# A change to a kernel

A Trainium2 kernel in raw Bass. Each change is traced through the code before it is run; then its result is given, and at the end why.

## The inputs

From the reference program:

~~~python
D_MODEL = 1024
BATCH = 1
SEQ = 1024
DEPTH = 1
DEC_BATCH = 1
DEC_SEQ = 32
PAST_LEN = 128
CHUNK = 64
D_MIX = D_MODEL
W_A = D_MIX // 2
W_B = D_MIX - W_A
LRU_BLOCKS = 8
LRU_BW = W_A // LRU_BLOCKS
CONV_W = 4
LRU_C = 8.0
H_B = 4
DK = W_B // H_B
DV = W_B // H_B
N_ADA = 6
PEER_HEADS = 8
N_KEYS = 128
N_EXPERTS = N_KEYS * N_KEYS
D_QUERY = 256
PEER_TOPK = 16
PEER_BLOCK = 128
EPS = 1e-6
OFF_XA = 0
OFF_GA = OFF_XA + W_A
OFF_Q = OFF_GA + W_A
OFF_K = OFF_Q + W_B
OFF_V = OFF_K + W_B
OFF_O = OFF_V + W_B
OFF_I = OFF_O + W_B
OFF_F = OFF_I + H_B
N_IN = OFF_F + H_B
kernel_name = 'hybrid_rglru_mlstm_peer_stream'
~~~

The reference program's inputs, by name, type and shape:

~~~text
x_prompt: float32 [1, 1024, 1024]
x_sample: float32 [1, 32, 1024]
c_prompt: float32 [1, 1024]
c_sample: float32 [1, 1024]
state_lru_h: float32 [1, 1, 512]
state_lru_conv: float32 [1, 1, 3, 512]
state_mlstm_C: float32 [1, 1, 4, 128, 128]
state_mlstm_n: float32 [1, 1, 4, 128]
state_mlstm_m: float32 [1, 1, 4]
norm1_w: float32 [1, 1024]
ada_w: float32 [1, 1024, 6144]
ada_b: float32 [1, 6144]
w_in: float32 [1, 1024, 3080]
b_in: float32 [1, 3080]
conv_w: float32 [1, 4, 512]
conv_b: float32 [1, 512]
lru_wr: float32 [1, 8, 64, 64]
lru_br: float32 [1, 512]
lru_wi: float32 [1, 8, 64, 64]
lru_bi: float32 [1, 512]
lru_lambda: float32 [1, 512]
mlstm_norm_w: float32 [1, 512]
w_out: float32 [1, 1024, 1024]
norm2_w: float32 [1, 1024]
peer_wq: float32 [1, 1024, 2048]
peer_k1: float32 [1, 128, 128]
peer_k2: float32 [1, 128, 128]
peer_u: float32 [1, 16384, 1024]
peer_v: float32 [1, 16384, 1024]
final_norm_w: float32 [1024]
~~~

## The kernel

This version passes the check below. Parts that the changes do not touch are left out, as marked.

~~~python
from contextlib import ExitStack
import concourse.bass as bass
from concourse import mybir
F32 = mybir.dt.float32
BF16 = mybir.dt.bfloat16
I32 = mybir.dt.int32
U32 = mybir.dt.uint32
ALU = mybir.AluOpType
ACT = mybir.ActivationFunctionType
AXX = mybir.AxisListType.X
P = 128
D = 1024
KD = D // P
SEQ, DEC = 1024, 32
T = SEQ + DEC
NT = SEQ // P + 1
# ... lines 17 to 19 left out
PAD = CONV_W - 1
LRU_C = 8.0
H_B = 4
DK = P
N_IN = 2 * W_A + 4 * W_B + 2 * H_B
HEADS, TOPK = 8, 16
GROUPS = P // DEC
S_STEPS = HEADS // GROUPS
TILE_SLOTS = HEADS * TOPK
RING = 8
N_SLOTS = (NT - 1) * TILE_SLOTS + S_STEPS * TOPK
DQ = 256
# ... lines 32 to 37 stand in the diff
NEG = -1.0e30
NEG_MAX = -3.0e38
S_AT = 5
K_ROUTE, K_GATE, K_W, K_FIN = 13, 2, 3, 3
# ... lines 42 to 44 left out
OUTS = [(1, SEQ, D), (1, DEC, D), (1, 1, W_A), (1, 1, PAD, W_A), (1, 1, H_B, DK, DK), (1, 1, H_B, DK),
        (1, 1, H_B), (1, 1, W_A), (1, 1, PAD, W_A), (1, 1, H_B, DK, DK), (1, 1, H_B, DK), (1, 1, H_B)]
def rows(t):
    return P if t < NT - 1 else DEC
# ... lines 49 to 51 left out
def build(nc, A, outs):
    with ExitStack() as ctx:
# ... lines 54 to 57 left out
        mod_dram = nc.dram_tensor("mod_dram", (2, 6 * D), F32, kind="Internal").ap()
        top_dram = nc.dram_tensor("top_dram", (H_B, T), F32, kind="Internal").ap()
        x1_dram = nc.dram_tensor("x1_dram", (T, D), F32, kind="Internal").ap()
        r_hT = sb("r_hT", [P, KD * T])
        r_qk = sb("r_qk", [P, NT * D])
        r_vo = sb("r_vo", [P, NT * (4 * 129 + 512)])
        r_yT = sb("r_yT", [P, KD * T])
        r_w = sb("r_w", [P, 12288])
        r_wq = sb("r_wq", [P, 4 * 516])
        ident = sb("ident", [P, P])
        ones = sb("ones", [P, P])
# ... lines 69 to 77 left out
        r_qs = sb("r_qs", [P, HEADS * DEC])
        hT = r_hT[:, :].rearrange("p (k t) -> p k t", k=KD)
        xin = r_vo[:, 0:NT * D].rearrange("p (t d) -> p t d", t=NT)
        ada = [a.rearrange("p (k n) -> p k n", k=KD) for a in (
            r_w[:, 0:4096], r_w[:, 4096:8192], r_w[:, 8192:12288], r_qk[:, 4096:8192])]
        ada_half = [r_w[:, 8192 + i * 2048:10240 + i * 2048].rearrange("p (k n) -> p k n", k=4) for i in range(2)]
# ... lines 84 to 91 stand in the diff
        yT = r_yT[:, :].rearrange("p (k t) -> p k t", k=KD)
        lru = [r_vo[:, i * XL:(i + 1) * XL] for i in range(8)] + [r_yT[:, 4 * T + i * XL:4 * T + (i + 1) * XL] for i in range(3)]
        xpad, ga, uu = lru[0:2], lru[2:4], lru[4:6]
        rr, ii, aa, dd, pp = lru[6], lru[7], lru[8], lru[9], lru[10]
        wv = r_w[:, 4096:8192].rearrange("p (k n) -> p k n", k=KD)
        wo = r_w[:, 8192:12288].rearrange("p (k n) -> p k n", k=KD)
        vext = r_vo[:, 0:NT * 516].rearrange("p (t h e) -> p t h e", t=NT, h=H_B)
        og = r_vo[:, NT * 516:NT * 1028].rearrange("p (t n) -> p t n", t=NT)
        ra = [r_yT[0:8, (4 + i) * T:(5 + i) * T] for i in range(4)]
        zif, fro, aro, mro = ra[0], ra[1][0:H_B], ra[2][0:H_B], ra[3][0:H_B]
        top_b = r_yT[:, 4 * T:8 * T].rearrange("p (h t) -> p h t", h=H_B)
        wst, nmr, wkr = (r_w[0:H_B, i * T:(i + 1) * T] for i in range(3))
# ... lines 104 to 106 left out
        yTB = [r_hT[:, a:a + 512].rearrange("p (h t) -> p h t", h=H_B) for a in (7360, 2592)]
        kwj = r_hT[:, 512:640]
        g1p, sh2b, a2b = hT[:, 3:5, 484:996], hT[:, 5:7, 484:996], r_wr[:, :]
        cst = r_wq[:, :].rearrange("p (b h e) -> p b h e", b=4, h=H_B)
        wout = r_w[:, 4096:12288].rearrange("p (c k n) -> p c k n", c=2, k=KD)
        xr = r_w[:, 0:3072].rearrange("p (s d) -> p s d", s=3)
        g1s = r_w[:, 3072:4096].rearrange("p (c n) -> p c n", c=2)
        h2 = r_qk[:, :].rearrange("p (t d) -> p t d", t=NT)
        wq_half = [r[:, 0:8192].rearrange("p (h k n) -> p h k n", h=4, k=KD) for r in (r_vo, r_hT)]
# ... lines 116 to 118 left out
        h2T = r_wq[:, 0:2 * D].rearrange("p (b k c) -> p b k c", b=2, k=KD)
# ... lines 120 to 139 left out
        g2b, fwb = r_wr[:, :], r_vo[:, 8192:8192 + D]
        h2Ts = r_hT[:, 8192:8192 + KD * DEC].rearrange("p (k c) -> p k c", k=KD)
        qs = [r_yT[:, 4096:4096 + HEADS * DEC], r_qs[:, :]]
        g2s = h2[0:DEC, 0, :]
        fdump = udump[0]
        at = [0]
        def col(n):
            at[0] += n
            return prm[:, at[0] - n:at[0]]
# ... lines 149 to 151 left out
        bif = col(1)
# ... lines 153 to 157 left out
        wif = col(64).rearrange("p (k n) -> p k n", k=KD)
# ... lines 159 to 173 left out
        wcr = col(NT)
        wcd = col(36).rearrange("p (c h) -> p c h", c=NT)
        wcb = col(36).rearrange("p (c h) -> p c h", c=NT)
# ... lines 177 to 183 stand in the diff
        nc8 = lt2
        assert at[0] <= 552, at[0]
        ra2 = sb("colsx", [P, NT * 16])
        colT = ra2[:, :].rearrange("p (t a h) -> p t a h", t=NT, a=4)
        nwb = r_wq[:, 3 * 516:3 * 516 + W_B]
        bvo = r_wr[:, :].rearrange("p (n w) -> p n w", n=2)
        ps = ctx.enter_context(nc.psum_tensor("ps", [P, 8, 512], F32))
# ... lines 191 to 194 left out
        half_ld, half_done, late_ld = ([sem(f"{n}{i}") for i in range(2)] for n in ("half_ld", "half_done", "late_ld"))
        ada_mm, mod_ev = sem("ada_mm"), sem("mod_ev")
        mod_st = [sem(f"mod_st{i}") for i in range(2)]
# ... lines 198 to 201 left out
        vo_ld, wout_ld = [sem("v_ld"), sem("o_ld")], [sem(f"wout_ld{c}") for c in range(2)]
        n2_ld = [sem(f"n2_ld{i}") for i in range(2)]
        z_mm, z_ev, lg_mm, lg_ev = (sem(n) for n in ("z_mm", "z_ev", "lg_mm", "lg_ev"))
# ... lines 205 to 213 left out
        h_rt, y_ready, y_tr, y_ev = sem("h_rt"), sem("y_ready"), sem("y_tr"), sem("y_ev")
        top_done, top_st, top_ld, d_cut, og_t = (sem(n) for n in ("top_done", "top_st", "top_ld", "d_cut", "og_t"))
        bc_ld, bcp_ld, o_ev = sem("bc_ld"), sem("bcp_ld"), sem("o_ev")
        xr_ld = [sem(f"xr_ld{i}") for i in range(3)]
        x1_st = [sem(f"x1_st{i}") for i in range(3)]
        o_mm, x1_ready, x1_sq, x1_rt, h2_ready, h2_tr, h2_ev = (sem(n) for n in (
            "o_mm", "x1_ready", "x1_sq", "x1_rt", "h2_ready", "h2_tr", "h2_ev"))
# ... lines 221 to 244 left out
            def link(self, ins):
                self.mark(ins)
                self.need()
# ... lines 248 to 257 left out
        def each_tile(eng, tile):
# ... lines 259 to 262 left out
            tile(NT - 2, 1, P, DEC)
            tile(NT - 1, 0, DEC, None)
# ... lines 265 to 268 left out
        x_rows = [A["x_prompt"][0, t * P:(t + 1) * P, :] for t in range(NT - 1)] + [A["x_sample"][0]]
# ... lines 270 to 276 left out
        VO = 51
        units = [(i, n) for i in range(NT - 2) for n in range(2)] + [(i, n) for n in range(2) for i in (NT - 2, NT - 1)]
        vo_bank = [(3, 6, 7, 2)[j % 4] for j in range(14)] + [7, 6, 7, 6]
        def evicted(i, n):
            return VO + units.index((i, n)) + 1
# ... lines 282 to 286 left out
        def _(sp):
            sp.dma_start(prm[:, 0:N_PRM], A["params"]).then_inc(ld_prm, 16)
            bias_rows = A["ada_b"][0].rearrange("(b n) -> b n", b=12)
            for b in range(4):
                sp.dma_start(ada[b], A["ada_w"][b].rearrange("p (k n) -> p k n", k=KD)).then_inc(ada_ld[b], 16)
# ... lines 292 to 294 left out
                if b == 0:
                    sp.dma_start(abias, bias_rows[0:4].partition_broadcast(2)).then_inc(ld_ab, 16)
            def load_z(i):
                if i < 8:
                    sp.wait_ge(ada_mm, 1 + i // 4)
                else:
# ... lines 301 to 306 stand in the diff
                    if b == 4:
                        sp.wait_ge(ada_mm, 3)
                    else:
                        sp.wait_ge(half_done[i], b - 4)
# ... lines 311 to 321 stand in the diff
            load_z(8)
            load_z(9)
            load_ada(5)
# ... lines 325 to 335 left out
            for n, dst in ((1, wo), (0, wv)):
# ... lines 337 to 339 left out
                else:
                    sp.wait_ge(z_mm, 48)
                sp.dma_start(dst, A["w_vo"][n].rearrange("p (k n) -> p k n", k=KD)).then_inc(vo_ld[n], 16)
            for c in range(2):
                sp.wait_ge(z_mm, VO + 16 + 2 * c)
                sp.dma_start(wout[:, c], A["w_out"][c].rearrange("p (k n) -> p k n", k=KD)).then_inc(wout_ld[c], 16)
            def load_wq(h):
                sp.dma_start(wqs[h], A["peer_wq"][h].rearrange("p (k n) -> p k n", k=KD)).then_inc(wq_ld[h], 16)
# ... lines 348 to 360 left out
            sp.wait_ge(o_mm, 2 * NT)
# ... lines 362 to 364 left out
            sp.dma_start(g2b, mod_dram[0, 5 * D:6 * D].partition_broadcast(P)).then_inc(g2_ld, 16)
            sp.dma_start(fwb, A["final_norm_w"].partition_broadcast(P)).then_inc(g2_ld, 16)
            for s in range(3):
                sp.wait_ge(x1_st[s], 48)
            x1_t = x1_dram[0:SEQ].rearrange("(t p) d -> t p d", p=P)
            y_t = outs[0][0].rearrange("(t p) d -> t p d", p=P)
            def finish(t, r, src, dst):
                sp.dma_start(x1s[0:r], src).then_inc(x1_ld, 16)
                sp.wait_ge(y_out, t + 1)
                sp.dma_start(dst, h2[0:r, t, :]).then_inc(y_st, 16)
# ... lines 375 to 378 left out
            sp.dma_start(g2s, mod_dram[1, 5 * D:6 * D].partition_broadcast(DEC)).then_inc(g2_ld, 16)
            finish(NT - 2, P, x1_t[NT - 2], y_t[NT - 2])
            finish(NT - 1, DEC, x1_dram[SEQ:T], outs[1][0])
            sp.wait_ge(y_st, 16 * NT)
        @block.gpsimd
        def _(pool):
            ch = Chain(pool, pool_step)
            for m, v in ((ident[:, :], 0.0), (seleye[:, :, :], 0.0), (ones[:, :], 1.0), (ssq, 1.0), (ssqh, 1.0), (ssq2, 1.0)):
# ... lines 387 to 392 left out
                           allow_small_or_imprecise_dtypes=True).then_inc(consts, 1)
            pool.dma_start(kTt[:, :, :], A["peer_kT"]).then_inc(kt_ld, 16)
            pool.dma_start(r_wr[:, :], A["lru_wri"]).then_inc(ld_wri, 16)
# ... lines 396 to 404 stand in the diff
            pool.dma_start(fro, zif[H_B:2 * H_B, :]).then_inc(f_ld, 16)
            pool.dma_start(cst[:, 2, :, 0:DK], A["state_mlstm_C"][0, 0].rearrange("h k v -> k h v")).then_inc(st_ld, 16)
            pool.dma_start(cst[:, 2, :, DK:DK + 1], A["state_mlstm_n"][0, 0].rearrange("h (k j) -> k h j", j=1),
                           allow_slow_non_contiguous=True).then_inc(st_ld, 16)
            def store(dst, src):
                n_out[0] += 16
                pool.dma_start(dst, src, allow_slow_non_contiguous=True).then_inc(out_st, 16)
# ... lines 412 to 421 left out
            def mod_rows(dst, c, s, n, done):
                src = mod_dram[s, c * D:(c + 1) * D].partition_broadcast(n)
                pool.dma_start(dst[0:n], src if dst is a2b else src.rearrange("p (c n) -> p c n", c=2)).then_inc(done, 16)
            def store_state(s, b):
                store(outs[4 + 5 * s][0, 0].rearrange("h k v -> k h v"), cst[:, b, :, 0:DK])
                store(outs[5 + 5 * s][0, 0].rearrange("h (k j) -> k h j", j=1), cst[:, b, :, DK:DK + 1])
# ... lines 428 to 433 left out
            pool.dma_start(top_b, top_dram[:, :].partition_broadcast(P)).then_inc(top_ld, 16)
# ... lines 435 to 440 left out
            cut_future(1)
            pool.wait_ge(c_upd, 1)
            store_state(1, 1)
# ... lines 444 to 450 stand in the diff
            cut_future(3)
            store_x1(0)
            cut_future(4)
            pool.wait_ge(h2_ready, 1)
            mod_rows(a2b, 4, 0, P, bcp_ld)
            mod_rows(sh2b, 3, 0, P, bcp_ld)
# ... lines 457 to 464 left out
            pool.wait_ge(o_mm, 2 * NT)
            table = A["peer_uv"]
# ... lines 467 to 486 left out
        def _(pe):
            def ada_block(b):
                pe.wait_ge(ada_ld[b], 16)
                if b >= 2:
                    pe.wait_ge(mod_ev, b - 1)
                out = ps[0:2, b % 2, :]
                for k in range(KD):
                    m = nc.tensor.matmul(out, csil[:, :, k], ada[b][:, k, :], start=k == 0, stop=k == KD - 1)
                m.then_inc(ada_mm, 1)
# ... lines 496 to 503 stand in the diff
            for b in range(4):
                ada_block(b)
            pe.wait_ge(mod_ev, 4)
# ... lines 507 to 521 left out
            unit = [0]
            def z_bank():
                u = unit[0]
                unit[0] += 1
                if u >= 4:
                    pe.wait_ge(z_ev, u - 3)
                return u % 4
            gunit = [0]
            nblk = 0
            for b in lb:
                if b[0] == "G":
# ... lines 533 to 536 left out
                    for w in (wrd, wid):
                        for g in range(3):
                            if gunit[0] >= 3:
                                pe.wait_ge(lg_ev, gunit[0] - 2)
# ... lines 541 to 547 left out
                for g, (c0, n) in enumerate(ZG):
# ... lines 549 to 553 left out
                    bank = z_bank()
                    for k in range(KD):
                        m = nc.tensor.matmul(ps[:, bank, 0:n], wblk[:, nblk % 8, k, :], hT[:, k, c0:c0 + n],
                                             start=k == 0, stop=k == KD - 1)
                    m.then_inc(z_mm, 1)
                nblk += 1
# ... lines 560 to 571 stand in the diff
                pe.wait_ge(lg_ev, 24)
                for t in range(NT):
                    r = rows(t)
                    for a, row in enumerate((wst, nmr, wkr, aro)):
                        nc.tensor.transpose(ps[0:r, 4, (t * 4 + a) * 4:(t * 4 + a) * 4 + 4], row[:, t * P:t * P + r],
                                            ident[0:H_B, 0:H_B])
                nc.tensor.matmul(ps[:, 4, 160:196], ones[0:H_B, :], wcd[0:H_B], start=True, stop=True).then_inc(row_tr, 1)
            def value_gate(j):
                i, n = units[j]
                t, bank = ORDER[i], vo_bank[j]
                r, w = rows(t), (wv, wo)[n]
                prior = [p for p in range(j) if vo_bank[p] == bank]
                if prior:
                    pe.wait_ge(z_ev, VO + prior[-1] + 1)
                elif bank == 7:
                    pe.wait_ge(mod_ev, 12)
                elif bank == 6:
                    pe.wait_ge(lg_ev, 24)
# ... lines 590 to 596 stand in the diff
                m.then_inc(z_mm, 1)
# ... lines 598 to 604 stand in the diff
                r = rows(t)
                if i >= 1:
                    pe.wait_ge(p_ready, i)
# ... lines 608 to 610 left out
            def products(i):
# ... lines 612 to 621 left out
                for h in range(H_B):
                    dst = ps[:, 5, h * 129:h * 129 + 129] if h < 3 else ps[:, 4, 258:387]
                    m = nc.tensor.matmul(dst, kw[0:r, h, :], vext[0:r, t, h, :], start=True, stop=True)
                m.then_inc(c_mm, 1)
            def heads(i):
# ... lines 627 to 631 left out
                else:
                    pe.wait_ge(z_ev, VO + 14)
                pe.wait_ge(p_ready, i + 1)
                for h in range(H_B):
                    dst = ps[0:r, 2, h * 129:h * 129 + 129] if h < 3 else ps[0:r, 3, 0:129]
                    m = nc.tensor.matmul(dst, prob[i % 2][0:r, h, 0:r], vext[0:r, t, h, :], start=True, stop=True)
# ... lines 638 to 641 left out
                src = t % 2 if t < NT - 1 else 2
                for h in range(H_B):
                    dst = ps[0:r, 3, 129 + h * 129:258 + h * 129] if h < 2 else ps[0:r, 4, (h - 2) * 129:(h - 1) * 129]
                    m = nc.tensor.matmul(dst, qk[:, t, 0, h, 0:r], cst[:, src, h, :], start=True, stop=True)
                m.then_inc(i_mm, 1)
            def turn_y(i):
# ... lines 648 to 650 left out
                if i >= 1:
                    pe.wait_ge(y_ev, i)
                for j in range(4):
                    m = nc.tensor.transpose(ps[:, 1, j * P:j * P + r], og[0:r, t, j * P:(j + 1) * P], ident[0:r, 0:r])
                m.then_inc(y_tr, 1)
            def project(i, c):
# ... lines 657 to 664 stand in the diff
                    pe.wait_ge(o_ev, 2 * i - 1 + c)
                for k in range(KD):
                    y = yT[:, k, t * P:t * P + r] if k < 4 else yTB[i % 2][:, k - 4, 0:r]
                    m = nc.tensor.matmul(ps[0:r, bank, :], y, wout[:, c, k, :],
                                         start=k == 0, stop=k == KD - 1)
                m.then_inc(o_mm, 1)
            turn_keys(0)
            products(0)
# ... lines 673 to 681 stand in the diff
                if i >= 2:
                    project(i - 2, 1)
                else:
                    value_gate(15 + 2 * i)
# ... lines 686 to 688 left out
            def turn(t, j, r):
# ... lines 690 to 692 left out
                for k in range(4):
                    m = nc.tensor.transpose(ps[:, 7, k * P:k * P + r],
                                            h2[0:r, t, (4 * j + k) * P:(4 * j + k + 1) * P], ident[0:r, 0:r])
                m.then_inc(h2_tr, 1)
            def turn_sample():
                pe.wait_ge(h2_ev, 2)
                pe.wait_ge(h2_ready, 1)
                for k in range(KD):
                    m = nc.tensor.transpose(ps[:, 7, k * DEC:(k + 1) * DEC], h2[0:DEC, NT - 1, k * P:(k + 1) * P],
                                            ident[0:DEC, 0:DEC])
                m.then_inc(s_tr, 1)
            def query(t, h, p):
# ... lines 705 to 713 left out
                if h == S_AT:
                    if t == 0:
                        pe.wait_ge(s_ev, 1)
                    for c in range(2):
                        for k in range(KD):
                            mm = nc.tensor.matmul(ps[:, 4, 2 * P + c * DEC:2 * P + (c + 1) * DEC],
# ... lines 720 to 744 left out
            pe.wait_ge(o_ev, 2 * (NT - 3) + 2)
# ... lines 746 to 752 left out
            pe.wait_ge(o_ev, 2 * (NT - 2) + 1)
# ... lines 754 to 759 left out
            pe.wait_ge(o_ev, 2 * NT)
# ... lines 761 to 776 left out
        def _(act):
# ... lines 778 to 802 left out
            unit = 0
            def evac_z(b):
                nonlocal unit
                kind, j, cb = blk(b)
                if kind == "xa":
                    dst, off = xpad[j % 2], PAD
                    if j >= 2:
                        act.wait_ge(conv_done, j - 1)
                elif kind == "ga":
                    dst, off = ga[j % 2], 0
                    if j >= 2:
                        act.wait_ge(lru_y, 2 * (j - 1))
                else:
                    dst = qk[:, :, 0 if kind == "q" else 1, j, :]
                scale, bias = (DK ** -0.5, binq[:, j:j + 1]) if kind == "q" else (1.0, binT[:, cb:cb + 1])
                for c0, n in ZG:
                    act.wait_ge(z_mm, unit + 1)
                    full = min(n, SEQ - c0)
                    z, zs = ps[:, unit % 4, 0:full], ps[:, unit % 4, full:n]
                    if kind in ("xa", "ga"):
                        prompt, sample = dst[:, off + c0:off + c0 + full], dst[:, off + SEQ + PAD:off + PAD + T]
                    else:
                        z = z.rearrange("p (t n) -> p t n", n=P)
                        prompt, sample = dst[:, c0 // P:(c0 + full) // P, :], dst[:, NT - 1, 0:DEC]
                    m = nc.scalar.activation(prompt, z, ACT.Identity, scale=scale, bias=bias)
                    if full < n:
                        m = nc.scalar.activation(sample, zs, ACT.Identity, scale=scale, bias=bias)
                    m.then_inc(z_ev, 1)
                    unit += 1
            def gates(f):
                if f:
                    act.wait_ge(lru_scan, f)
                for w, (dst, bias) in enumerate(((rr, hbr), (ii, hbi))):
                    for g in range(3):
                        v = f * 6 + w * 3 + g
                        act.wait_ge(lg_mm, v + 1)
                        nc.scalar.activation(dst[:, g * LG:(g + 1) * LG], ps[:, 4 + v % 3, 0:LG], ACT.Tanh, scale=0.5,
                                             bias=bias[:, f:f + 1]).then_inc(lg_ev, 1)
            def decays(f):
                act.wait_ge(lg_ev, 6 * f + 3)
                if f:
                    act.wait_ge(lru_scan, f)
                nc.scalar.activation(aa[:, 0:UL], rr[:, 0:UL], ACT.Exp, scale=nc4[:, f:f + 1], bias=nc4[:, f:f + 1])
                ch.link(nc.scalar.activation(dd[:, 0:UL], rr[:, 0:UL], ACT.Exp, scale=nc8[:, f:f + 1], bias=nc8[:, f:f + 1]))
                nc.scalar.activation(rr[:, 0:UL], rr[:, 0:UL], ACT.Tanh, scale=c4[:, f:f + 1],
                                     bias=c4[:, f:f + 1]).then_inc(lru_ac, 1)
# ... lines 849 to 855 left out
            for b in lb:
                if b[0] != "G":
                    evac_z(b)
# ... lines 859 to 869 stand in the diff
                act.wait_ge(z_ev, evicted(i, 1))
                nc.scalar.activation(og[0:r, t, :], og[0:r, t, :], ACT.Tanh, scale=0.5).then_inc(og_t, 1)
            act.wait_ge(f_abs, 1)
# ... lines 873 to 880 left out
            def decay_exp(i):
# ... lines 882 to 888 left out
                for h in range(H_B):
                    m = nc.scalar.activation(decay[0:r, h, 0:r], top_b[0:r, h, t * P:t * P + r], ACT.Exp, scale=-1.0,
                                             bias=colT[0:r, t, 3, h:h + 1])
# ... lines 892 to 907 left out
            def head_roots(i):
                r = rows(ORDER[i])
                act.wait_ge(h_sq, 4 * i + 4)
                nc.scalar.activation(ssqh[0:r, 4 * i:4 * i + 4], ssqh[0:r, 4 * i:4 * i + 4], ACT.Sqrt, scale=1.0 / DK,
                                     bias=epsc[0:r]).then_inc(h_rt, 1)
            def turned_y(i):
                r = rows(ORDER[i])
                act.wait_ge(y_tr, i + 1)
                if i >= 2:
                    act.wait_ge(o_mm, 2 * i - 2)
                nc.scalar.activation(yTB[i % 2][:, :, 0:r], ps[:, 1, :].rearrange("p (j t) -> p j t", j=4)[:, :, 0:r],
                                     ACT.Copy).then_inc(y_ev, 1)
            def x1_norm(i):
# ... lines 921 to 923 left out
                nc.scalar.activation(h2[0:r, t, :], xr[0:r, i % 3, :], ACT.Square, accum_out=ssq2[0:r, i:i + 1]).then_inc(x1_sq, 1)
            def x1_root(i):
                r = rows(ORDER[i])
                act.wait_ge(x1_sq, i + 1)
                nc.scalar.activation(ssq2[0:r, i:i + 1], ssq2[0:r, i:i + 1], ACT.Sqrt, scale=1.0 / D,
                                     bias=epsc[0:r]).then_inc(x1_rt, 1)
# ... lines 930 to 980 left out
            def norm(m):
                act.wait_ge(r_mm, m + 2)
                act.wait_ge(r_cp, m + 1)
                nc.scalar.activation(qrt, ps[:, 6, 0:1], ACT.Sqrt, scale=1.0 / DQ, bias=epsc).then_inc(q_rt, 1)
            def softmax(m):
                act.wait_ge(p_in, m + 1)
                nc.scalar.activation(pexp, sv, ACT.Exp, scale=qrs, bias=nsv0, accum_out=psm).then_inc(p_exp, 1)
            wch = Chain(act, w_step)
            def weight(t, h, r, j):
# ... lines 990 to 997 left out
                wch.link(nc.scalar.activation(wc[:, i:i + 1], th[:, i:i + 1], ACT.Identity, scale=gd[:, i:i + 1],
                                              bias=gd[:, i:i + 1]))
# ... lines 1000 to 1040 left out
        def _(dve):
# ... lines 1042 to 1046 left out
            link(V.tensor_scalar(ce, ce, 1.0, None, ALU.add))
            link(V.reciprocal(ce, ce))
            V.tensor_tensor(csil, cT, ce, ALU.mult).then_inc(c_silu, 1)
            def mod_row(b):
                dve.wait_ge(ada_mm, b + 1)
                V.tensor_tensor(modrow[:, b % 4, :], ps[0:2, b % 2, :], abias[:, b, :], ALU.add).then_inc(mod_ev, 1)
# ... lines 1053 to 1056 left out
            V.tensor_scalar(ssq, ssq, 1.0 / D, EPS, ALU.mult, ALU.add).then_inc(x_sq, 1)
# ... lines 1058 to 1065 left out
            for s in range(2):
                m = V.scalar_tensor_tensor(mul1[:, s, :], modT[:, 1, :, s], 1.0, n1T, ALU.add, ALU.mult)
# ... lines 1068 to 1072 left out
            def evict_x(t):
                r, s = rows(t), stream(t)
                dve.wait_ge(x_tr, 2 * t + 1)
                for k in range(4):
                    m = V.tensor_scalar(hT[:, k, t * P:t * P + r], ps[:, 4 + 2 * (t % 2), k * P:k * P + r], mul1[:, s, k:k + 1],
                                        modT[:, 0, k, s:s + 1], ALU.mult, ALU.add)
# ... lines 1079 to 1093 stand in the diff
                    i = k // 4
                    if k % 4 == 0:
                        dve.wait_ge(half_ld[i], 16 * (b - 3))
                    for s in range(2):
                        w, c = ada_half[i][:, k % 4, :], csil[:, s, k:k + 1]
                        if k == 0:
                            m = V.tensor_scalar(acc[s], w, c, None, ALU.mult)
                        else:
                            m = V.scalar_tensor_tensor(acc[s], w, c, acc[s], ALU.mult, ALU.add)
# ... lines 1103 to 1107 left out
                    else:
                        m.then_inc(half_done[i], 1)
                        dve.wait_ge(half_done[i], b - 3)
# ... lines 1111 to 1119 stand in the diff
                link(V.tensor_scalar(w, y, 2.0, None, ALU.add))
                link(V.reciprocal(w, w))
                link(V.tensor_tensor(y, y, w, ALU.mult))
                link(V.tensor_tensor(w, y, y, ALU.mult))
                link(V.tensor_scalar(p, w, LOG1P[-1], None, ALU.mult))
                for c in reversed(LOG1P[:-1]):
                    link(V.scalar_tensor_tensor(p, p, c, w, ALU.add, ALU.mult))
                link(V.scalar_tensor_tensor(p, p, 1.0, y, ALU.add, ALU.mult))
# ... lines 1128 to 1131 left out
            link(V.tensor_tensor(c4, c4, lt1, ALU.add))
# ... lines 1133 to 1140 left out
            for i in range(2):
                link(V.memset(xpad[i][:, 0:PAD], 0.0))
                link(V.memset(ga[i][:, SEQ:SEQ + PAD], 0.0))
            V.tensor_scalar(binq, binT[:, 8:12], DK ** -0.5, None, ALU.mult).then_inc(c8_ready, 1)
            def conv(f):
                x, u = xpad[f % 2], uu[f % 2][:, 0:UL]
                link(V.tensor_copy(x[:, PAD + SEQ:2 * PAD + SEQ], cv0[:, f, :]))
                dve.wait_ge(z_ev, 3 * (zblocks.index(f"xa{f}") + 1))
                link(V.tensor_scalar(u, x[:, 0:UL], convw[:, 0, f:f + 1], convb[:, f:f + 1], ALU.mult, ALU.add))
                for k in range(1, CONV_W):
                    link(V.scalar_tensor_tensor(u, x[:, k:k + UL], convw[:, k, f:f + 1], u, ALU.mult, ALU.add))
                link(V.tensor_copy(cvn[:, 0, f, :], x[:, SEQ:SEQ + PAD]))
                V.tensor_copy(cvn[:, 1, f, :], x[:, UL:XL]).then_inc(conv_done, 1)
            def gate_values(f):
                i, u = ii[:, 0:UL], uu[f % 2][:, 0:UL]
                dve.wait_ge(lg_ev, 6 * f + 6)
                link(V.scalar_tensor_tensor(i, i, 1.0, u, ALU.add, ALU.mult))
            def inner(f):
                th, d, p, g = rr[:, 0:UL], dd[:, 0:UL], pp[:, 0:UL], ga[f % 2][:, 0:UL]
                dve.wait_ge(z_ev, 3 * (zblocks.index(f"ga{f}") + 1))
                link(V.tensor_tensor(p, g, g, ALU.mult))
                link(V.tensor_scalar(p, p, GELU_C, 1.0, ALU.mult, ALU.add))
                link(V.tensor_tensor(p, p, g, ALU.mult))
                dve.wait_ge(lru_ac, f + 1)
                V.scalar_tensor_tensor(d, d, 1.0, th, ALU.add, ALU.mult).then_inc(lru_d3, 1)
            def outer(f):
                i, a, d, p, u, g = ii[:, 0:UL], aa[:, 0:UL], dd[:, 0:UL], pp[:, 0:UL], uu[f % 2][:, 0:UL], ga[f % 2][:, 0:UL]
                s0 = SEQ + PAD
                dve.wait_ge(lru_d4a, 2 * f + 1)
                link(V.scalar_tensor_tensor(p, p, 1.0, g, ALU.add, ALU.mult))
# ... lines 1171 to 1173 left out
                link(V.tensor_tensor_scan(u[:, 0:SEQ], a[:, 0:SEQ], i[:, 0:SEQ], 0.0, ALU.mult, ALU.add))
                V.tensor_tensor_scan(u[:, s0:UL], a[:, s0:UL], i[:, s0:UL], h0T[:, f:f + 1], ALU.mult, ALU.add).then_inc(lru_scan, 1)
                dve.wait_ge(lru_scan, f + 1)
                link(V.tensor_copy(hl[:, 0, f:f + 1], u[:, SEQ - 1:SEQ]))
                link(V.tensor_copy(hl[:, 1, f:f + 1], u[:, UL - 1:UL]))
                V.scalar_tensor_tensor(yT[:, f, 0:SEQ], u[:, 0:SEQ], 0.5, p[:, 0:SEQ], ALU.mult, ALU.mult).then_inc(lru_y, 1)
                V.scalar_tensor_tensor(yT[:, f, SEQ:T], u[:, s0:UL], 0.5, p[:, s0:UL], ALU.mult, ALU.mult).then_inc(lru_y, 1)
# ... lines 1181 to 1194 left out
                    ada_part(6 + 2 * f)
            def evict_unit(j):
                i, n = units[j]
# ... lines 1198 to 1203 stand in the diff
                V.tensor_tensor(vext[0:r, t, :, 0:DK] if n == 0 else og[0:r, t, :], z, b, ALU.add).then_inc(z_ev, 1)
                if n == 0:
                    link(V.memset(vext[0:r, t, :, DK:DK + 1], 1.0))
# ... lines 1207 to 1209 left out
            def gate_out(i):
# ... lines 1211 to 1213 left out
                link(V.scalar_tensor_tensor(og[0:r, t, :], og[0:r, t, :], 1.0, nwb[0:r, :], ALU.add, ALU.mult))
            dve.wait_ge(f_ld, 16)
            dve.wait_ge(z_mm, 48)
# ... lines 1217 to 1221 left out
            dve.wait_ge(z_ev, 51)
            evict_vo(0)
            for t in range(NT):
                c = slice(t * P, t * P + rows(t))
                link(V.tensor_tensor_scan(wst[:, c], ones[0:H_B, 0:rows(t)], fro[:, c], 0.0, ALU.mult, ALU.add))
            link(V.tensor_tensor(aro, zif[0:H_B, :], wst, ALU.subtract))
            link(V.memset(mprev[0:H_B, 0:1], 0.0))
            evict_vo(1)
            for t in range(NT):
                c, e = slice(t * P, t * P + rows(t)), t * P + rows(t)
                link(V.tensor_tensor_scan(mro[:, c], aro[:, c], aro[:, c], mprev[0:H_B, t:t + 1], ALU.max, ALU.max))
                nxt = mprev[0:H_B, t + 1:t + 2] if t < NT - 2 else mend[0:H_B, stream(t):stream(t) + 1]
                link(V.tensor_tensor(nxt, wst[:, e - 1:e], mro[:, e - 1:e], ALU.add))
# ... lines 1235 to 1242 left out
            for t in range(NT):
                c = slice(t * P, t * P + rows(t))
# ... lines 1245 to 1260 left out
            V.tensor_copy(colT[0:DEC, NT - 1], ps[0:DEC, 4, 16 * (NT - 1):16 * NT].rearrange("p (a h) -> p a h", a=4)).then_inc(col_ready, 1)
# ... lines 1262 to 1280 left out
            def carry(i):
                t = ORDER[i]
                src, dst = (t % 2, (t + 1) % 2) if t < NT - 1 else (2, 1)
# ... lines 1284 to 1290 left out
                for h in range(H_B):
                    add = ps[:, 5, h * 129:h * 129 + 129] if h < 3 else ps[:, 4, 258:387]
                    m = V.scalar_tensor_tensor(cst[:, dst, h, :], cst[:, src, h, :], wcb[:, t, h:h + 1], add, ALU.mult, ALU.add)
# ... lines 1294 to 1298 left out
            def mixed_heads(i):
# ... lines 1300 to 1304 left out
                for h in range(H_B):
                    old = ps[0:r, 3, 129 + h * 129:258 + h * 129] if h < 2 else ps[0:r, 4, (h - 2) * 129:(h - 1) * 129]
                    m = V.scalar_tensor_tensor(n[0:r, h, :], old, colT[0:r, t, 0, h:h + 1], n[0:r, h, :], ALU.mult, ALU.add)
# ... lines 1308 to 1312 left out
                link(V.scalar_tensor_tensor(den[0:r], n[0:r, :, DK], -1.0, n[0:r, :, DK], ALU.mult, ALU.max))
                link(V.tensor_tensor(den[0:r], den[0:r], colT[0:r, t, 1, :], ALU.max))
                link(V.reciprocal(rden[0:r], den[0:r]))
                V.tensor_tensor(hh[0:r], n[0:r, :, 0:DK],
                                rden[0:r].unsqueeze(2).broadcast_to([r, H_B, DK]), ALU.mult).then_inc(h_ready, 1)
                dve.wait_ge(h_ready, i + 1)
            def gated(i):
# ... lines 1320 to 1323 left out
                for h in range(H_B):
                    m = V.scalar_tensor_tensor(og[0:r, t, h * P:(h + 1) * P], hh[0:r, h, :],
                                               rsth[0:r, 4 * i + h:4 * i + h + 1], og[0:r, t, h * P:(h + 1) * P], ALU.mult, ALU.mult)
                m.then_inc(y_ready, 1)
            def projected(i, c):
                t = ORDER[i]
                r = rows(t)
                g1 = g1s if t == NT - 1 else g1p
# ... lines 1332 to 1337 stand in the diff
                t = ORDER[i]
                r = rows(t)
                dve.wait_ge(o_ev, 2 * i + 2)
                dve.wait_ge(xr_ld[i % 3], 16 * (i // 3 + 1))
                V.tensor_tensor(xr[0:r, i % 3, :], xr[0:r, i % 3, :], h2[0:r, t, :], ALU.add).then_inc(x1_ready, 1)
            def scaled(i):
# ... lines 1344 to 1349 left out
                link(V.scalar_tensor_tensor(h2[0:r, t, :], xr[0:r, i % 3, :], rstd2[0:r, i:i + 1], a2b[0:r], ALU.mult, ALU.mult))
                b = h2[0:r, t, :].rearrange("p (c n) -> p c n", c=2)
                V.tensor_tensor(b, b, sh2b[0:r], ALU.add).then_inc(h2_ready, 1)
            keys(0)
            weights(0)
            for i in range(NT):
                if i + 1 < NT:
                    keys(i + 1)
# ... lines 1358 to 1366 stand in the diff
                if i >= 1:
                    gated(i - 1)
# ... lines 1369 to 1374 stand in the diff
                    evict_unit(15 + 2 * i)
                if i < 3:
                    gate_out(3 + 2 * i)
# ... lines 1378 to 1386 left out
            s2 = [slice(c * P, (c + 1) * P) for c in range(2)]
            half = [slice(c * TOPK, (c + 1) * TOPK) for c in range(2)]
            lo = [slice(c * TOPK, c * TOPK + 8) for c in range(2)]
            hi = [slice(c * TOPK + 8, c * TOPK + 16) for c in range(2)]
# ... lines 1391 to 1410 left out
            def next_places():
# ... lines 1412 to 1415 left out
                rc.mark(V.tensor_tensor(cand.rearrange("p (a b) -> p a b", a=TOPK),
                                        top[:, 0:TOPK].unsqueeze(2).broadcast_to([P, TOPK, TOPK]),
                                        top[:, TOPK:2 * TOPK].unsqueeze(1).broadcast_to([P, TOPK, TOPK]), ALU.add))
# ... lines 1419 to 1456 left out
            def experts(h):
# ... lines 1458 to 1462 left out
                V.scalar_tensor_tensor(gidx_t[:, h, :], e12[:, half[0]], float(P), e12[:, half[1]],
                                       ALU.mult, ALU.add).then_inc(idx_ready, 1)
# ... lines 1465 to 1490 left out
            def final_square(t, r):
# ... lines 1492 to 1494 left out
                V.tensor_scalar(frs[0:r], fss[0:r], 1.0 / D, EPS, ALU.mult, ALU.add).then_inc(f_var, 1)
# ... lines 1496 to 1589 left out
            final_sum(NT - 1, 0, DEC)
            final_square(NT - 1, DEC)
            final_scale(NT - 1, DEC)
def kernel(**inputs):
    import numpy as _np
# ... lines 1595 to 1597 left out
    arrays, A = {}, {}
    laid = dict(inputs)
    u, v = laid.pop("peer_u"), laid.pop("peer_v")
    laid["peer_uv"] = _np.concatenate([_np.asarray(u)[0], _np.asarray(v)[0]], axis=1)
    col = lambda a, n: _np.asarray(a).reshape(n, P).T
    win = _np.asarray(laid.pop("w_in"))[0].reshape(KD, P, N_IN)
    params = _np.zeros((P, N_PRM), _np.float32)
    parts = [col(laid.pop("c_prompt")[0], KD), col(laid.pop("c_sample")[0], KD), col(laid.pop("norm1_w")[0], KD),
             col(laid["b_in"][0, 0:2048], 16), _np.zeros((P, 1), _np.float32),
             _np.concatenate([col(w, FT) for w in _np.asarray(laid.pop("conv_w"))[0]], axis=1)]
    parts += [col(laid.pop(nm)[0], FT) for nm in ("conv_b", "lru_br", "lru_bi", "lru_lambda")]
    parts += [col(laid.pop("state_lru_h")[0, 0], FT),
# ... lines 1610 to 1616 stand in the diff
    for i, nm in enumerate(("lru_wr", "lru_wi")):
        w = _np.asarray(laid.pop(nm))[0].reshape(FT, 2, 64, 64)
        for half in range(2):
            wri[i, half, :, :, half, :] = w[:, half].transpose(1, 0, 2)
    laid["lru_wri"] = wri.transpose(1, 2, 0, 3, 4, 5).reshape(P, 2 * FT * P)
    laid["ada_w"] = _np.asarray(laid["ada_w"])[0].reshape(KD, P, 12, 512).transpose(2, 1, 0, 3).reshape(12, P, KD * 512)
    laid["w_lin"] = win[:, :, 0:2048].reshape(KD, P, 16, P).transpose(2, 1, 0, 3).reshape(16, P, D)
    laid["w_vo"] = win[:, :, 2048:3072].reshape(KD, P, 2, 512).transpose(2, 1, 0, 3).reshape(2, P, KD * 512)
    laid["w_out"] = _np.asarray(laid["w_out"])[0].reshape(KD, P, 2, 512).transpose(2, 1, 0, 3).reshape(2, P, KD * 512)
    laid["peer_wq"] = _np.asarray(laid["peer_wq"])[0].reshape(KD, P, HEADS, DQ).transpose(2, 1, 0, 3).reshape(HEADS, P, KD * DQ)
    laid["peer_kT"] = _np.stack([_np.asarray(laid.pop(nm))[0].T for nm in ("peer_k1", "peer_k2")], axis=1)
    for name, a in laid.items():
        a = _np.ascontiguousarray(a)
        arrays[f"in_{name}"] = a
        A[name] = nc.dram_tensor(f"in_{name}", a.shape, mybir.dt.from_np(a.dtype), kind="ExternalInput").ap()
    outs = [nc.dram_tensor(f"out_{i}", s, F32, kind="ExternalOutput").ap() for i, s in enumerate(OUTS)]
    build(nc, A, outs)
    r = _run(nc, [arrays], core_ids=[0])
    return tuple(r.results[0][f"out_{i}"] for i in range(len(OUTS)))
~~~

## The check

Each version is built for the chip and then run in the instruction-level simulator with its race detector on. The run must end, and the outputs must be finite and agree with the reference within bounds. A version can fail by a data race, a semaphore race, a deadlock, NaN or inf, wrong values, a read of memory that it has not written, or a refusal by the build. The simulator fills memory that was never written with NaN and refuses most reads of bytes that still belong to an earlier tile.

## Change 1, to the kernel above

~~~diff
--- before.py
+++ after.py
@@ -32,6 +32,7 @@
 EPS = 1e-6
 N_PRM = 162
 ZG = [(0, 384), (384, 384), (768, 288)]
+QT = T // 4
 XL = PAD + SEQ + PAD + DEC
 UL = XL - PAD
 LG = UL // 3
@@ -84,8 +85,7 @@
         abias = r_yT[0:2, 2048:4096].rearrange("p (b n) -> p b n", b=4)
         modrow = r_yT[0:2, 0:2048].rearrange("p (b n) -> p b n", b=4)
         acc = [r_yT[:, 7424 + s * 512:7936 + s * 512] for s in range(2)]
-        late_bias = [r_wq[0:2, i * 512:(i + 1) * 512] for i in range(2)]
-        late_row = [r_wq[0:2, 1024:1536], r_vo[0:2, 8704:9216]]
+        late_bias, late_row = ([r_wq[:, a + i * 256:a + (i + 1) * 256] for i in range(2)] for a in (0, 512))
         sq_junk = r_qk[:, 0:1024]
         wblk = r_w[:, 0:8192].rearrange("p (s k n) -> p s k n", s=8, k=KD)
         qk = r_qk[:, :].rearrange("p (t a h n) -> p t a h n", t=NT, a=2, h=H_B)
@@ -177,7 +177,6 @@
         den = col(4)
         rden = col(4)
         epsc = col(1)
-        pick2 = col(4)
         sel32 = col(DEC)
         ssq2 = col(NT)
         rstd2 = col(NT)
@@ -301,6 +300,9 @@
                     sp.wait_ge(z_mm, 3 * (i - 7))
                 sp.dma_start(wblk[:, i % 8], A["w_lin"][blk(zblocks[i])[2]].rearrange("p (k n) -> p k n", k=KD))\
                     .then_inc(w_ld[i % 8], 16)
+            def spread(dst, src, done):
+                for q in range(2):
+                    sp.dma_start(dst[64 * q:64 * q + 64], src[256 * q:256 * q + 256].partition_broadcast(64)).then_inc(done, 16)
             def load_ada(b):
                 w = A["ada_w"][b].rearrange("p (k n) -> p k n", k=KD)
                 for i in range(2):
@@ -311,11 +313,10 @@
                     sp.dma_start(ada_half[i], w[:, 4 * i:4 * i + 4, :]).then_inc(half_ld[i], 16)
                 if b >= 6:
                     sp.wait_ge(mod_ev, b - 1)
-                sp.dma_start(late_bias[b % 2], bias_rows[b].partition_broadcast(2)).then_inc(late_ld[b % 2], 16)
+                spread(late_bias[b % 2], bias_rows[b], late_ld[b % 2])
                 if b in (8, 9):
-                    sp.wait_ge(mod_st[b % 2], 32)
-                    sp.dma_start(late_row[b % 2], A["norm2_w"][0, (b - 8) * 512:(b - 7) * 512].partition_broadcast(2))\
-                        .then_inc(n2_ld[b % 2], 16)
+                    sp.wait_ge(mod_st[b % 2], 64)
+                    spread(late_row[b % 2], A["norm2_w"][0, (b - 8) * 512:(b - 7) * 512], n2_ld[b % 2])
             for i in range(8):
                 load_z(i)
             load_ada(4)
@@ -396,9 +397,11 @@
             pool.dma_start(nwb[:, :], A["mlstm_norm_w"][0].partition_broadcast(P)).then_inc(ld_nw, 16)
             for b in range(4, 12):
                 pool.wait_ge(mod_ev, b + 1)
-                pool.dma_start(mod_dram[:, b * 512:(b + 1) * 512], late_row[b % 2]).then_inc(mod_st[b % 2], 16)
+                for q in range(2):
+                    pool.dma_start(mod_dram[:, b * 512 + q * 256:b * 512 + (q + 1) * 256],
+                                   late_row[b % 2][64 * q:64 * q + 64:32, :]).then_inc(mod_st[b % 2], 16)
             for s in range(2):
-                pool.wait_ge(mod_st[s], 64)
+                pool.wait_ge(mod_st[s], 128)
             pool.wait_ge(lg_mm, 24)
             pool.dma_start(r_wr[:, :], A["b_in"][0, 2048:2048 + 2 * W_B].partition_broadcast(P)).then_inc(ld_wri, 16)
             pool.wait_ge(z_ev, 51)
@@ -444,7 +447,7 @@
             assert n_out[0] == SAMPLE_STORES, n_out[0]
             cut_future(2)
             pool.wait_ge(z_ev, VO + 2 * NT)
-            mod_rows(g1s, 2, 1, DEC, bc_ld)
+            mod_rows(g1s, 2, 1, P, bc_ld)
             mod_rows(g1p, 2, 0, P, bc_ld)
             mod_rows(a2b, 4, 1, DEC, bc_ld)
             mod_rows(sh2b, 3, 1, DEC, bc_ld)
@@ -496,8 +499,9 @@
             def ada_sum(b):
                 pe.wait_ge(half_done[1], b - 3)
                 pe.wait_ge(mod_ev, b)
-                for s in range(2):
-                    m = nc.tensor.matmul(ps[0:2, 7, :], pick2[:, 2 * s:2 * s + 2], acc[s], start=s == 0, stop=s == 1)
+                for j in range(4):
+                    m = nc.tensor.matmul(ps[32 * j:32 * j + 32, 7, 0:256], ones[:, 0:32],
+                                         acc[j % 2][:, 256 * (j // 2):256 * (j // 2) + 256], start=True, stop=True)
                 m.then_inc(ada_mm, 1)
             pe.wait_ge(consts, 1)
             pe.wait_ge(c_silu, 1)
@@ -560,12 +564,12 @@
                 if b in sums:
                     ada_sum(sums[b])
             pe.wait_ge(ld_prm, 16)
-            for c0, n in ZG:
-                bank = z_bank()
-                for k in range(KD):
-                    m = nc.tensor.matmul(ps[0:8, bank, 0:n], wif[:, k, :], hT[:, k, c0:c0 + n],
+            bank = z_bank()
+            for k in range(KD):
+                for j in range(4):
+                    m = nc.tensor.matmul(ps[32 * j:32 * j + 8, bank, 0:QT], wif[:, k, :], hT[:, k, j * QT:(j + 1) * QT],
                                          start=k == 0, stop=k == KD - 1)
-                m.then_inc(z_mm, 1)
+            m.then_inc(z_mm, 3)
             ROWS_AT = 11
             def turn_rows():
                 pe.wait_ge(row_exp, 1)
@@ -590,7 +594,15 @@
                 else:
                     pe.wait_ge(z_ev, 48 if bank == 3 else VO)
                 if i == 0:
-                    pe.wait_ge(vo_ld[n], 16)
+                    pe.wait_ge(vo_ld[0], 16)
+                    pe.wait_ge(vo_ld[1], 16)
+                    for k in range(KD):
+                        for j in range(4):
+                            m = nc.tensor.matmul(ps[32 * j:32 * j + 32, bank, 0:256], hT[:, k, SEQ:T],
+                                                 (wv, wo)[j // 2][:, k, 256 * (j % 2):256 * (j % 2) + 256],
+                                                 start=k == 0, stop=k == KD - 1)
+                    m.then_inc(z_mm, 2)
+                    return
                 for k in range(KD):
                     m = nc.tensor.matmul(ps[0:r, bank, :], hT[:, k, t * P:t * P + r], w[:, k, :],
                                          start=k == 0, stop=k == KD - 1)
@@ -598,7 +610,8 @@
             for j in range(14):
                 if j == ROWS_AT:
                     turn_rows()
-                value_gate(j)
+                if j != 1:
+                    value_gate(j)
             pe.wait_ge(col_ready, 2)
             def turn_keys(i):
                 t = ORDER[i]
@@ -657,8 +670,18 @@
                 t = ORDER[i]
                 r = rows(t)
                 if i == 0:
-                    pe.wait_ge(wout_ld[c], 16)
+                    pe.wait_ge(wout_ld[0], 16)
+                    pe.wait_ge(wout_ld[1], 16)
                     pe.wait_ge(z_ev, VO + 2 * NT)
+                    pe.wait_ge(y_ev, 1)
+                    for k in range(KD):
+                        y = yT[:, k, SEQ:T] if k < 4 else yTB[0][:, k - 4, 0:DEC]
+                        for j in range(4):
+                            m = nc.tensor.matmul(ps[32 * j:32 * j + 32, 6, 0:256], y,
+                                                 wout[:, j // 2, k, 256 * (j % 2):256 * (j % 2) + 256],
+                                                 start=k == 0, stop=k == KD - 1)
+                    m.then_inc(o_mm, 2)
+                    return
                 pe.wait_ge(y_ev, i + 1)
                 bank = project_bank(i, c)
                 if bank >= 6 and i >= 1:
@@ -673,9 +696,9 @@
             for i in range(NT):
                 if i + 1 < NT:
                     turn_keys(i + 1)
-                if i >= 2:
+                if i >= 3:
                     project(i - 2, 0)
-                else:
+                elif i < 2:
                     value_gate(14 + 2 * i)
                 if i + 1 < NT:
                     products(i + 1)
@@ -859,11 +882,11 @@
                 for fn, f in after.get(b, []):
                     fn(f)
             act.wait_ge(lru_y, 2 * FT)
-            for c0, n in ZG:
-                act.wait_ge(z_mm, unit + 1)
-                nc.scalar.activation(zif[:, c0:c0 + n], ps[0:8, unit % 4, 0:n], ACT.Identity,
-                                     bias=bif[0:8]).then_inc(z_ev, 1)
-                unit += 1
+            act.wait_ge(z_mm, unit + 3)
+            for j in range(4):
+                m = nc.scalar.activation(zif[:, j * QT:(j + 1) * QT], ps[32 * j:32 * j + 8, unit % 4, 0:QT], ACT.Identity,
+                                         bias=bif[32 * j:32 * j + 8])
+            m.then_inc(z_ev, 3)
             def open_gate(i):
                 t = ORDER[i]
                 r = rows(t)
@@ -1079,15 +1102,15 @@
                 m.then_inc(x_evd, 1)
             def late_mod_row(b):
                 dve.wait_ge(ada_mm, b + 1)
-                dve.wait_ge(late_ld[b % 2], 16 * (b // 2 - 1))
+                dve.wait_ge(late_ld[b % 2], 32 * (b // 2 - 1))
                 if b >= 6:
-                    dve.wait_ge(mod_st[b % 2], 16 * (b // 2 - 2))
+                    dve.wait_ge(mod_st[b % 2], 32 * (b // 2 - 2))
                 if b in (8, 9):
-                    link(V.tensor_tensor(late_bias[b % 2], ps[0:2, 7, :], late_bias[b % 2], ALU.add))
-                    dve.wait_ge(n2_ld[b % 2], 16)
+                    link(V.tensor_tensor(late_bias[b % 2], ps[:, 7, 0:256], late_bias[b % 2], ALU.add))
+                    dve.wait_ge(n2_ld[b % 2], 32)
                     V.scalar_tensor_tensor(late_row[b % 2], late_bias[b % 2], 1.0, late_row[b % 2], ALU.add, ALU.mult).then_inc(mod_ev, 1)
                 else:
-                    V.tensor_tensor(late_row[b % 2], ps[0:2, 7, :], late_bias[b % 2], ALU.add).then_inc(mod_ev, 1)
+                    V.tensor_tensor(late_row[b % 2], ps[:, 7, 0:256], late_bias[b % 2], ALU.add).then_inc(mod_ev, 1)
             def ada_part(b):
                 dve.wait_ge(ada_mm, b)
                 for k in range(KD):
@@ -1111,9 +1134,6 @@
                         ch.need()
             for t in range(NT):
                 evict_x(t)
-            link(V.memset(pick2, 0.0))
-            link(V.memset(pick2[:, 0:1], 1.0))
-            link(V.memset(pick2[:, 3:4], 1.0))
             link(V.memset(epsc, EPS))
             V.scalar_tensor_tensor(lt1, lam, -1.0, lam, ALU.mult, ALU.max).then_inc(lam_abs, 1)
             def log1p(y, w, p):
@@ -1198,6 +1218,18 @@
                 t = ORDER[i]
                 r = rows(t)
                 dve.wait_ge(z_mm, VO + j + 1)
+                if i == 0:
+                    for q in range(2):
+                        p = slice(64 * n + 32 * q, 64 * n + 32 * q + 32)
+                        z, b = ps[p, vo_bank[0], 0:256], bvo[p, n, 256 * q:256 * q + 256]
+                        if n == 0:
+                            z, b = (x.rearrange("p (h e) -> p h e", h=2) for x in (z, b))
+                        m = V.tensor_tensor(vext[0:DEC, t, 2 * q:2 * q + 2, 0:DK] if n == 0 else og[0:DEC, t, 256 * q:256 * q + 256],
+                                            z, b, ALU.add)
+                    m.then_inc(z_ev, 1)
+                    if n == 0:
+                        link(V.memset(vext[0:DEC, t, :, DK:DK + 1], 1.0))
+                    return
                 z, b = ps[0:r, vo_bank[j], :], bvo[0:r, n, :]
                 if n == 0:
                     z, b = (x.rearrange("p (h e) -> p h e", h=H_B) for x in (z, b))
@@ -1332,6 +1364,13 @@
                 if i == 0 and c == 0:
                     dve.wait_ge(bc_ld, 64)
                 dve.wait_ge(o_mm, 2 * i + c + 1)
+                if i == 0:
+                    for q in range(2):
+                        p, n = slice(64 * c + 32 * q, 64 * c + 32 * q + 32), slice(256 * q, 256 * q + 256)
+                        m = V.tensor_tensor(h2[0:DEC, t, c * 512 + 256 * q:c * 512 + 256 * q + 256], ps[p, 6, 0:256],
+                                            g1s[p, c, n], ALU.mult)
+                    m.then_inc(o_ev, 1)
+                    return
                 V.tensor_tensor(h2[0:r, t, c * 512:(c + 1) * 512], ps[0:r, project_bank(i, c), :], g1[0:r, c, :],
                                 ALU.mult).then_inc(o_ev, 1)
             def residual(i):
@@ -1358,9 +1397,9 @@
                 carry(i)
                 if i >= 1:
                     mixed_heads(i - 1)
-                if i >= 2:
+                if i >= 3:
                     projected(i - 2, 0)
-                else:
+                elif i < 2:
                     evict_unit(14 + 2 * i)
                 if i + 1 < NT:
                     weights(i + 1)
@@ -1369,6 +1408,8 @@
                 if i >= 3:
                     scaled(i - 3)
                 if i >= 2:
+                    if i == 2:
+                        projected(0, 0)
                     projected(i - 2, 1)
                     residual(i - 2)
                 else:
@@ -1610,7 +1651,8 @@
               _np.asarray(laid.pop("state_lru_conv"))[0, 0].reshape(PAD, FT, P).transpose(2, 1, 0).reshape(P, FT * PAD),
               _np.zeros((P, NT), _np.float32), win[:, :, 3072:3080].transpose(1, 0, 2).reshape(P, 64)]
     params[:, :] = _np.concatenate(parts, axis=1)
-    params[0:8, 40] = _np.asarray(laid["b_in"])[0, 3072:3080]
+    for j in range(4):
+        params[32 * j:32 * j + 8, 40] = _np.asarray(laid["b_in"])[0, 3072:3080]
     params[0:H_B, 97] = _np.asarray(laid.pop("state_mlstm_m"))[0, 0]
     laid["params"] = params
     wri = _np.zeros((2, 2, 64, FT, 2, 64), _np.float32)
~~~

### Trace

1. The hunks, in order.
 - QT = 1056/4 = 264.
 - late_bias and late_row become [128,256] pieces of r_wq, columns 0-511 and 512-1023. pick2 goes.
 - sp: `spread` issues two 64-partition broadcasts (late_ld, n2_ld). The mod_st wait goes 32 to 64.
 - pool: two mod_dram stores per block, with a final wait of 128. g1s is filled on P partitions.
 - PE `ada_sum`: four column tiles in bank 7.
 - PE gate logits: four column tiles in one bank, z_mm +3.
 - PE value_gate(0): units 0 and 1 in bank 3, z_mm +2, unit 1 skipped.
 - PE project: (0,0) and (0,1) merged in bank 6, o_mm +2, issued at project(0,1).
 - ACT: zif from four quadrants, z_ev +3.
 - DVE: late_mod_row, evict_unit, projected and the loop order.
 - Host: b_in gate bias replicated at rows 32j.

2. Late rows, layout. Tile j writes partitions 32j with `acc[j % 2]`, half j//2, so j=0..3 give (s0,q0), (s1,q0), (s0,q1), (s1,q1). `late_row[b % 2][64 * q:64 * q + 64:32, :]` picks partitions 64q and 64q+32, that is s0 and s1 for half q, and stores to columns b*512+q*256. The bias for half q sits on partitions 64q..64q+63. This agrees. Each tile has its own quadrant, so its `start=True` clears no other tile's bits. The stationary `ones` is filled by pool at the start and PE waits `consts`; the linking lines are left out.

3. Late rows, counts. Each parity gets 32 per block. At b=6 DVE waits late_ld 64 and mod_st 32; at b=8 mod_st 64 and n2_ld 32; at b=10 late_ld 128 and mod_st 96. The pool end is 4*32 = 128. Could DMAs of two blocks mix in one count? Block 6's store waits for mod_ev 7, which follows DVE's wait for mod_st 32, so each count is a full total. sp's b=6 bias waits for mod_ev 5, after block 4 was consumed. Closed.

4. Aliases in r_wq. late_row[0] is columns 512-767, and cst buffer 0 ends at 516. Could a DVE write of cst 0 meet the store's read? The f_ld DMA is issued by pool after `pool.wait_ge(mod_st[s], 128)`, and DVE waits `f_ld` before the mLSTM part, so later writes are ordered. cst 2 starts at 1032 and nwb at 1548, both clear of column 1024. Any earlier initialisation of cst is in left-out lines.

5. pick2. Its three memsets and the only printed reader go together. It was a column block after the DMA-filled 162, so the parameter layout holds and the total shrinks.

6. Gate logits. z_bank has u=48: bank 0, wait z_ev 45, matching block 44, the last user of bank 0. k is outer and j inner, four open groups in one bank. The Trainium skill page on PSUM says groups in different quadrants of one bank are independent. z_mm goes 48 to 51. ACT waits `unit + 3` = 51 and reads bank 48%4 = 0. Output columns 264j..264j+263 cover 1056. Bias rows 32j..32j+7 of column 40 are filled by the host (8+8+8+16 = 40). z_ev goes 48 to 51. Printed waits are at 48 and 51, so the skip loses none. An increment of 3 on a compute instruction: the overview states compute semaphores go by 1; whether the builder refuses 3 is not shown.

7. value_gate(0). Bank 3 waits z_ev 48. Tile j holds (wv, wo)[j//2], half j%2, at partitions 32j = 64n+32q, which is the `p` in evict_unit. `vo_bank[0]` is 3 for both. z_mm goes to 53; unit 0 waits 52 and unit 1 waits 53. value_gate(5) on bank 6 finds prior 1 and waits z_ev 53, which unit 1's eviction still supplies. Both vo_ld are waited. bvo is broadcast on all partitions, and each DVE op has one PSUM and one SBUF input. Closed.

8. g1s on 128 partitions. bc_ld stays at 64 after four DMAs. DVE reads `g1s[p, c, n]` at the same quadrant as the PSUM input. Columns 3072-4095 are free after z_ev VO+18 to the same extent as the printed aliases show.

9. Merged projection, values. Partition 32j holds wout half j//2, quarter j%2. projected(0,c) reads 64c+32q and writes h2 columns c*512+256q. Correct. wout_ld both, z_ev VO+18 and y_ev 1 are waited. VO+18 also frees bank 6 from units 15 and 17.

10. Merged projection, loop order. PE i=2: turn_keys(3), products(3), project(0,1). DVE i=2: keys(3), carry(2), mixed_heads(1), weights(3), gated(1), projected(0,0), projected(0,1), residual(0). The second projection already sat at this place on both engines, so no new cycle appears.

11. Reuse of bank 6 afterwards. The general wait is `pe.wait_ge(o_ev, 2 * i - 1 + c)` under `bank >= 6 and i >= 1`. It is exactly the count of projected(i-1, c), so a bank was tied to its c. For (1,0) the wait is o_ev 1. Now bank 6 holds both halves of i=0, and projected(0,1) reads `ps[p, 6, 0:256]` on partitions 64..127, signalling only o_ev 2. Is bank 6 the bank of c=0? project_bank is left out. After the loop, PE waits o_ev 2*(NT-3)+2 = 14, the count of (6,1), and `turn` writes bank 7. That fits bank 7 for c=1 and bank 6 for c=0.

12. Does another wait order project(1,0) after projected(0,1)? PE i=3 issues turn_keys(4), which waits p_ready 4; by heads' p_ready i+1 that is weights(3), earlier on DVE than projected(0,0). project(1,0) then waits y_ev 2: ACT's turned_y(1) after y_tr 2, which comes from gated(1), also before projected(0,0). o_ev 1 comes from projected(0,0). None reaches projected(0,1). PE may write ps[0:128,6] while DVE reads ps[64:128,6]. The PSUM page names a TensorE write against a VectorE read in one bank and quadrant as a collision.

13. Were the mapping 7-c, (1,0) would go to bank 7 and (1,1) on bank 6 would wait o_ev 2, and all would hold. The tail wait speaks against that.

14. Weighing. Layouts, counts and host data close. The one unclosed access is project(1,0)'s write of bank 6 guarded by o_ev 1 while the second half of the sample projection is still to be read. The forecast is a data race on PSUM bank 6, with the left-out project_bank as the remaining doubt and the increment of 3 a lesser one.

Verdict before the run: it fails with a data race (chance of passing: 40 in 100).

### Result

The version failed with a data race.

~~~text
PsumBankConflict: PSUM bank conflict (core 0): DVE READ(ps) and the earlier PE WRITE(ps) both use PSUM bank 3, partitions 64-95, and nothing orders them: the earlier instruction is PE instruction #648 and engine DVE is only synchronized with PE instructions through #624.
Prior Instruction I-4497 :  PE Matmult out=[dt.float32@ps_set+1536:[[4096, 128], [1, 512]]] in=[dt.float32@r_w_set+7680:[[12288, 128], [1, 512]], dt.float32@r_hT_set+7520:[[8448, 128], [1, 128]]] start_tensor_calc=False stop_tensor_calc=True tile_size=(128, 128) tile_position=(0, 0)  update:S[z_mm]++1
Current Instruction I-21424 : DVE TensorTensor wait:S[z_mm]>=53 out=[dt.float32@r_vo_set+8740:[[9252, 32], [1, 256]]] in=[dt.float32@ps_set+263680:[[4096, 32], [1, 256]], dt.float32@r_wr_set+66048:[[1024, 32], [1, 256]]] op=AluOpType.add 
~~~

## Trying a fix

The message names a DVE read of bank 3, partitions 64-95, waiting for z_mm 53: unit 1's eviction, at 64n + 32q with n = 1, q = 0. The PE write ends at r_w 7680 = 4096 + 7*512 (`wv`, k = 7) and r_hT 7520 = 7*1056 + 128 (tile 1): unit 4. `value_gate(0)` now puts units 0 and 1 in bank 3, but `vo_bank[1]` is still 6. So `value_gate(4)` finds prior unit 0 and waits for z_ev 52, while unit 1's eviction signals 53. One repair is to record unit 1 in bank 3; the table does this, and gives bank 6's first use at unit 5 its `lg_ev` wait back. The same slip is in `project`: (1, 0), likely on bank 6, waits for o_ev 1, although the second half is read until o_ev 2.

~~~diff
--- before.py
+++ after.py
@@ -276,5 +276,5 @@
         VO = 51
         units = [(i, n) for i in range(NT - 2) for n in range(2)] + [(i, n) for n in range(2) for i in (NT - 2, NT - 1)]
-        vo_bank = [(3, 6, 7, 2)[j % 4] for j in range(14)] + [7, 6, 7, 6]
+        vo_bank = [3 if j == 1 else (3, 6, 7, 2)[j % 4] for j in range(14)] + [7, 6, 7, 6]
         def evicted(i, n):
             return VO + units.index((i, n)) + 1
@@ -686,5 +686,5 @@
                 bank = project_bank(i, c)
                 if bank >= 6 and i >= 1:
-                    pe.wait_ge(o_ev, 2 * i - 1 + c)
+                    pe.wait_ge(o_ev, max(2, 2 * i - 1 + c))
                 for k in range(KD):
                     y = yT[:, k, t * P:t * P + r] if k < 4 else yTB[i % 2][:, k - 4, 0:r]
~~~

Unit 4 now waits for z_ev 53, which unit 5 needed before, and unit 1's eviction needs only z_mm 53, so no cycle arises. Unit 5 keeps that order behind unit 4. In `project`, o_ev 2 follows o_ev 1 on DVE and needs nothing that PE issues after the merged projection. The remaining risk is a left-out user of `vo_bank`, or a later fault hidden so far, such as an alias of the wider g1s rows. Chance of passing: 77 in 100.

The patched version passed the check.

The patched version passed, so the reported race is gone in the simulator; it was not run on a chip. The table entry cures the fault, giving up only the overlap of unit 4's write with unit 1's read. No run tested the `project` hunk alone, and it rests on the left-out `project_bank`. The regained `lg_ev` wait was likely redundant: z_ev 53 already counts ACT's later increment of 3.

## Why change 1 failed

An engine may write a bank again only after the earlier reads by other engines in each quadrant that the write touches. The PSUM page and the message give this rule. `pe.wait_ge(z_ev, VO + prior[-1] + 1)` names one eviction, which was enough while a bank held only one unit at a time: unit 1 sat in bank 6.

A chip can be harmed: an overlap raises PSUM_COLLISION and spoils reads, and an early overwrite loses unit 1's values.

The trace in hindsight. The forecast of a data race was right, but by another pair than the one reported: steps 11 to 14 blame bank 6 in the projection.
- Step 7 ends "Closed." after testing only unit 5 on bank 6. It misses unit 4 on bank 3. It also passes over the lg_ev 24 wait that went with `value_gate(1)`, though the z_ev 53 wait likely kept that order.
- Step 14's "The one unclosed access" is false: unit 4's write is another.

Steps 11 to 13 rest on the left-out `project_bank`. The patched version raises that wait from 1 to 2, so it lacks the suspected fault; no run shows whether it was real. The increments of 3 passed in the patched version; that settles nothing about the chip.

To carry over. When two units are merged into one PSUM bank but evicted separately, recompute the wait of every next user of that bank, since a formula naming one prior unit can miss the second reader. List also the waits that a skipped unit carried.
